# A change to a kernel

A Trainium2 kernel in Tile for eight cores. Each change is traced through the code before it is run; then its result is given, and at the end why.

## The inputs

From the reference program:

~~~python
D_MODEL = 1024
BATCH = 1
SEQ = 512
DEPTH = 1
CONV_GROUPS = 8
ATTN_HEADS = 8
HEAD_DIM = D_MODEL // (CONV_GROUPS + ATTN_HEADS)
CONV_WIDTH = CONV_GROUPS * HEAD_DIM
ATTN_WIDTH = ATTN_HEADS * HEAD_DIM
MIX_WIDTH = CONV_WIDTH + ATTN_WIDTH
IN_WIDTH = 3 * CONV_WIDTH + 3 * ATTN_WIDTH
CONV_K = 3
MOBA_BLOCK = 256
MOBA_TOPK = 3
ATTN_Q_CHUNK = 64
PEER_HEADS = 8
PEER_NKEYS = 128
PEER_N_EXPERTS = PEER_NKEYS * PEER_NKEYS
PEER_DKEY = 256
PEER_TOPK = 16
PEER_TOKEN_CHUNK = 128
NORM_EPS = 1e-6
NEG_INF = -1e30
kernel_name = "hybrid_conv_moba_peer_block"
_drawn_inputs = setup_float32
def setup_float32(seed: int = 0) -> dict:
    key = jax.random.key(0)
    ks = jax.random.split(key, 16)
    D = D_MODEL
    def nrm(k, shape, scale):
        return jax.random.normal(k, shape, jnp.float32) * scale
    return {
        "x": nrm(ks[0], (BATCH, SEQ, D), 1.0),
        "c": nrm(ks[1], (BATCH, D), 1.0),
        "ada_w": nrm(ks[2], (DEPTH, D, 6 * D), 0.5 * D ** -0.5),
        "ada_b": nrm(ks[3], (DEPTH, 6 * D), 0.02),
        "mix_pre_gain": 1.0 + nrm(ks[4], (DEPTH, D), 0.02),
        "mix_post_gain": 1.0 + nrm(ks[5], (DEPTH, D), 0.02),
        "w_in": nrm(ks[6], (DEPTH, D, IN_WIDTH), D ** -0.5),
        "conv_w": nrm(ks[7], (DEPTH, CONV_K, CONV_WIDTH), CONV_K ** -0.5),
        "group_gain": 1.0 + nrm(ks[8], (DEPTH, MIX_WIDTH), 0.02),
        "w_out": nrm(ks[9], (DEPTH, MIX_WIDTH, D), MIX_WIDTH ** -0.5),
        "ffn_pre_gain": 1.0 + nrm(ks[10], (DEPTH, D), 0.02),
        "ffn_post_gain": 1.0 + nrm(ks[11], (DEPTH, D), 0.02),
        "peer_wq": nrm(ks[12], (DEPTH, D, PEER_HEADS * PEER_DKEY), D ** -0.5),
        "peer_keys": nrm(ks[13], (DEPTH, PEER_HEADS, 2, PEER_NKEYS, PEER_DKEY // 2), (PEER_DKEY // 2) ** -0.5),
        "peer_u": nrm(ks[14], (DEPTH, PEER_N_EXPERTS, D), D ** -0.5),
        "peer_v": nrm(ks[15], (DEPTH, PEER_N_EXPERTS, D), D ** -0.5),
    }
def setup_float32(seed=0):
    import zlib
    import numpy as np
    out = dict(_drawn_inputs(seed))
    spreads = {}
    factors = {}
    for name, (base, spread) in spreads.items():
        noise = np.random.default_rng([zlib.crc32(name.encode()), seed]).standard_normal(out[name].shape)
        drawn = base * np.exp(spread * noise) if base else spread * noise
        out[name] = __import__('jax').numpy.asarray(drawn.astype(out[name].dtype))
    for name, factor in factors.items():
        out[name] = (out[name] * factor).astype(out[name].dtype)
    return out
def setup_inputs():
    return {k: jnp.asarray(v).astype(jnp.bfloat16) for k, v in setup_float32(0).items()}
~~~

## The kernel

This version passes the check below.

~~~python
import numpy as np
import ml_dtypes
from concourse import mybir
import concourse.bass as bass
FP = mybir.dt.float32
BF = mybir.dt.bfloat16
FR = mybir.dt.float32r
U32 = mybir.dt.uint32
AF = mybir.ActivationFunctionType
ALU = mybir.AluOpType
AX = mybir.AxisListType
GRP = [list(range(8))]
EPS = 1e-6
ALL = ("core_a", "core_b", "hbm")
def input_shard_spec():
    return {
        "x": (None, ALL, None),
        "peer_wq": (None, None, ALL),
        "peer_keys": (None, ALL, None, None, None),
        "peer_u": (None, ALL, None),
        "peer_v": (None, ALL, None),
    }
def _consts():
    p = np.arange(128)
    ident = np.eye(128)
    mask = np.where(p[None, :] <= p[:, None], 0.0, -1e30)
    blk = (p[:, None] // 64 == p[None, :] // 64).astype(np.float64)
    selb = np.zeros((128, 4, 64))
    for b in range(4):
        for m in range(64):
            j, bb = m // 4, m % 4
            if bb == b:
                selb[np.arange(8) * 16 + j, b, m] = 1.0
    same = (p[:, None] // 4 == p[None, :] // 4).astype(np.float64)
    return np.concatenate([ident, mask, blk, same, selb.reshape(128, 256)], axis=1).astype(ml_dtypes.bfloat16)
def kernel(tc, ins, outs):
    nc = tc.nc
    V, S, T, P, D = nc.vector, nc.scalar, nc.tensor, nc.gpsimd, nc.sync
    pid = nc.partition_id()
    PE, ACT, DVE = mybir.EngineType.PE, mybir.EngineType.Activation, mybir.EngineType.DVE
    def cc(stream, out, in_, **kw):
        with tc.collective(replica_groups=GRP, shared_outs=[out], sems=1, stream=stream) as c:
            (recv,) = c.sems
            inc = c.remote_dma_broadcast_einops(out, in_, remote_sem=recv, **kw)
            c.wait_inc(recv, inc, acquire=[out])
    def cc_many(stream, sends):
        with tc.collective(
            replica_groups=GRP, shared_outs=[o for o, _, _ in sends], sems=len(sends), stream=stream
        ) as c:
            inc = [
                c.remote_dma_broadcast_einops(o, i, remote_sem=r, **kw) for (o, i, kw), r in zip(sends, c.sems)
            ]
            for (o, _, _), r, n in zip(sends, c.sems, inc):
                c.wait_inc(r, n, acquire=[o])
    def gate(dma, on):
        tc.add_manual_dep(
            dma.ins, on.ins.name,
            mybir.DependencyInfo(mybir.DependencyClass.Sync, mybir.DependencyReason.DATA), reason="load order",
        )
    psp = tc.psum_pool(name="psum", bufs=6)
    ps = psp.__enter__()
    def bank(shape, dt=FP):
        return ps.tile(shape, dt, name="bank", tag="b")
    def ubank(shape, dt=FP):
        return ps.tile(shape, dt, name="ubank", tag="u", bufs=2)
    keepc = tc.sbuf_pool(name="keep", bufs=1)
    kp = keepc.__enter__()
    cst = kp.tile([128, 3 * 128 + 256], BF, name="cst")
    ident = kp.tile([128, 128], BF, name="ident")
    mask = cst[:, 0:128]
    selb = cst[:, 384:640].rearrange("p (b m) -> p b m", b=4)
    identf = kp.tile([128, 128], FP, name="identf")
    blk = cst[:, 128:256]
    ones = kp.tile([128, 128], BF, name="ones")
    samef = kp.tile([128, 128], FP, name="samef")
    io = kp.tile([128, 128, 16], BF, name="io")
    sel = kp.tile([128, 16], BF, name="sel")
    uv = [kp.tile([128, 2, 1024], BF, name=f"u{i}", tag=f"uv{i}") for i in range(8)]
    uT = kp.tile([128, 8, 2048], BF, name="uT", tag="uT")
    wqr = kp.tile([128, 8, 256], FR, name="wqr")
    kT = kp.tile([128, 2, 128], FR, name="kT")
    x1n = kp.tile([64, 4, 256], FP, name="x1n")
    gp2n = kp.tile([64, 256], FP, name="gp2n")
    x1 = kp.tile([128, 8, 64], FP, name="x1")
    h2b = [kp.tile([128, 4, 64], BF, name=f"h2b{h}") for h in range(2)]
    h2l = [kp.tile([128, 4, 64], BF, name=f"h2l{h}") for h in range(2)]
    h2bg = [kp.tile([128, 8, 4, 64], BF, name=f"h2bg{h}") for h in range(2)]
    h2lg = [kp.tile([128, 8, 4, 64], BF, name=f"h2lg{h}") for h in range(2)]
    gp2 = kp.tile([128, 8], FP, name="gp2")
    g2x = kp.tile([128, 2, 16, 4], FP, name="g2x")
    x1x = kp.tile([128, 2, 64, 4], FP, name="x1x")
    epsb = kp.tile([128, 1], FP, name="epsb")
    ctab = nc.inline_tensor(_consts(), name="ctab")
    mixc = tc.sbuf_pool(name="mix", bufs=1)
    mx = mixc.__enter__()
    ms = tc.manual_schedule(engines={PE, ACT, DVE, mybir.EngineType.SP, mybir.EngineType.Pool})
    ms.__enter__()
    vc = mx.tile([8, 128], BF, name="vc")
    va = mx.tile([56, 128], BF, name="va")
    vb = mx.tile([64, 128], BF, name="vb")
    rows = lambda ap: ap.rearrange("(a b) -> a b", b=128)
    xo = mx.tile([64, 1024], BF, name="xo")
    S.dma_start(out=vc[:], in_=rows(ins["c"][0]))
    S.dma_start(out=xo[:], in_=ins["x"][0])
    S.dma_start(out=ident[:], in_=ctab[:, 0:128])
    S.dma_start(out=va[0:8, :], in_=rows(ins["mix_pre_gain"][0]))
    S.dma_start(out=va[8:56, :], in_=rows(ins["ada_b"][0]))
    S.preload_act_table_set("natural_log_exp_and_others")
    V.memset(vb[:], 0.0)
    V.memset(epsb[:], EPS)
    V.memset(ones[:], 1.0)
    wadav = ins["ada_w"][0].rearrange("(k p) n -> p k n", p=128)
    wa = [mx.tile([128, 4, 256], BF, name=f"wa{h}") for h in range(2)]
    for h in range(2):
        D.dma_start(out=wa[h][:], in_=wadav[:, 4 * h : 4 * h + 4, bass.ds(pid * 256, 256)])
    wi = mx.tile([128, 8, 6, 64], BF, name="wi")
    winv = ins["w_in"][0].rearrange("(k p) (s r n) -> p k s r n", p=128, s=6, r=8)
    def wload(slot, sec):
        return D.dma_start(
            out=wi[:, :, slot, :], in_=winv[:, :, sec, bass.ds(pid, 1), :].rearrange("p k o n -> p k (o n)")
        )
    for slot, sec in ((1, 3), (3, 4), (0, 1), (2, 2)):
        wload(slot, sec)
    bulk = []
    def load(out, in_, on=None):
        d = D.dma_start(out=out, in_=in_)
        if len(bulk) > 2:
            gate(d, bulk[-3])
        if on is not None:
            gate(d, on)
        bulk.append(d)
    uview = ins["peer_u"][0].rearrange("(i p) d -> p i d", p=128)
    vview = ins["peer_v"][0].rearrange("(i p) d -> p i d", p=128)
    wb = mx.tile([128, 8, 512], BF, name="wb")
    wo = mx.tile([128, 8, 1024], BF, name="wo")
    wov = ins["w_out"][0].rearrange("(h r p) d -> h p r d", h=2, r=8)
    wq = mx.tile([128, 8, 256], BF, name="wq")
    keys = mx.tile([128, 2, 128], BF, name="keys")
    P.dma_start(out=vb[0:8, :], in_=rows(ins["mix_post_gain"][0]))
    P.dma_start(out=vb[8:16, :], in_=rows(ins["ffn_pre_gain"][0]))
    P.dma_start(out=vb[16:24, :], in_=rows(ins["ffn_post_gain"][0]))
    gg2 = ins["group_gain"][0].rearrange("(h r p) -> h r p", h=2, r=8)
    for h in range(2):
        P.dma_start(out=vb[24:32, h * 64 : (h + 1) * 64], in_=gg2[h])
    P.dma_start(out=vb[32:56, 0:64], in_=ins["conv_w"][0].rearrange("k (r p) -> (k r) p", r=8))
    P.iota(io[:], pattern=[[1, 128], [0, 16]], base=0, channel_multiplier=0, allow_small_or_imprecise_dtypes=True)
    P.tensor_copy(sel[:], ident[:, bass.ds(pid * 16, 16)])
    ups = {}
    def ut_t(i, bk):
        ups[i] = bk([128, 8, 128], BF)
        for k in range(8):
            T.transpose(ups[i][:, k, :], uv[i // 2][:, i % 2, k * 128 : (k + 1) * 128], ident[:])
    def ut_e(i, h, f):
        f(uT[:, h * 4 : h * 4 + 4, i * 128 : (i + 1) * 128], ups[i][:, h * 4 : h * 4 + 4, :])
    def ut(i, engs):
        ut_t(i, ubank)
        for h in range(2):
            ut_e(i, h, V.tensor_copy if engs[h] == "v" else S.copy)
    def warm(n, bk=ubank):
        wp = bk([128, 128])
        for _ in range(n):
            T.matmul(wp[:], ident[:], ident[:], start=True, stop=True)
    ss = mx.tile([64, 1], FP, name="ss")
    rs = mx.tile([64, 1], FP, name="rs")
    junk = mx.tile([64, 1024], BF, name="junk")
    xn = mx.tile([64, 1024], BF, name="xn")
    V.scalar_tensor_tensor(junk[:], xo[:], 1.0, xo[:], op0=ALU.mult, op1=ALU.mult, accum_out=ss[:])
    cps0 = ubank([128, 8], BF)
    T.transpose(cps0[:], vc[:], ident[0:8, 0:8])
    sg = mx.tile([128, 8], FP, name="sg")
    S.activation(sg[:], cps0[:], AF.Exp, scale=-1.0)
    S.activation(rs[:], ss[:], AF.Ln, scale=1.0 / 1024, bias=epsb[0:64])
    S.activation(rs[:], rs[:], AF.Exp, scale=-0.5)
    V.tensor_scalar_add(sg[:], sg[:], 1.0)
    V.reciprocal(sg[:], sg[:])
    V.tensor_mul(sg[:], cps0[:], sg[:])
    sc = mx.tile([128, 8, 2], BF, name="sc")
    V.tensor_copy(sc[:, :, 0], sg[:])
    V.tensor_sub(sc[:, :, 1], sg[:], sc[:, :, 0])
    V.tensor_scalar_mul(xn[:], xo[:], rs[:])
    def matvec(w, nb, name):
        mps = ubank([128, nb, 2])
        for i in range(nb):
            for k in range(8):
                T.matmul(mps[:, i, :], w(k)[:, i * 128 : (i + 1) * 128], sc[:, k, :], start=(k == 0), stop=(k == 7))
        mown = mx.tile([128, nb], FP, name=name)
        return mown, V.tensor_reduce(mown[:], mps[:], axis=AX.X, op=ALU.add)
    warm(19)
    m1o, m1i = matvec(lambda k: wa[k // 4][:, k % 4], 2, "m1o")
    xnT = [bank([128, 4, 64], BF) for _ in range(2)]
    for k in range(8):
        T.transpose(xnT[k // 4][:, k % 4, :], xn[:, k * 128 : (k + 1) * 128], ident[0:64, 0:64])
    xTo = [mx.tile([128, 4, 64], BF, name=f"xTo{h}") for h in range(2)]
    hT = [mx.tile([128, 8, 4, 64], BF, name=f"hT{h}") for h in range(2)]
    V.tensor_copy(xTo[0][:], xnT[0][:])
    S.copy(xTo[1][:], xnT[1][:])
    V.tensor_copy(identf[:], ident[:])
    mod1 = mx.tile([128, 16], FP, name="mod1")
    mod2 = mx.tile([128, 32], FP, name="mod2")
    cc_many(
        "m",
        [(mod1[:].rearrange("p (r i) -> p r i", r=8), m1o[:], dict(repeat="R p i -> S p R i"))]
        + [
            (
                hT[h][:].rearrange("p r k m -> p r (k m)"), xTo[h][:].rearrange("p k m -> p (k m)"),
                dict(repeat="R p f -> S p R f"),
            )
            for h in range(2)
        ],
    )
    vps = ubank([128, 56], BF)
    T.transpose(vps[:], va[:], ident[0:56, 0:56])
    vT = mx.tile([128, 56], FP, name="vT")
    V.tensor_copy(vT[:], vps[:])
    warm(24, bank)
    vps2 = ubank([128, 64], BF)
    T.transpose(vps2[:], vb[:], ident[0:64, 0:64])
    vT2 = mx.tile([128, 64], FP, name="vT2")
    ggo = mx.tile([128, 1], FP, name="ggo")
    dcw = mx.tile([64, 3, 64], FR, name="dcw")
    cwo = mx.tile([64, 3], FP, name="cwo")
    a1 = mx.tile([128, 8], FP, name="a1")
    shb = mx.tile([128, 8], BF, name="shb")
    bia = mx.tile([128, 3], FP, name="bia")
    bq = mx.tile([128, 1], FP, name="bq")
    wis = [mx.tile([128, 4, 64], BF, name=f"wis{k}") for k in range(8)]
    wit = [mx.tile([128, 2, 64], BF, name=f"wit{k}") for k in range(8)]
    V.tensor_add(mod1[:, 8:16], mod1[:, 8:16], vT[:, 16:24])
    a1i = V.scalar_tensor_tensor(a1[:], mod1[:, 8:16], 1.0, vT[:, 0:8], op0=ALU.add, op1=ALU.mult)
    V.tensor_add(shb[:], mod1[:, 0:8], vT[:, 8:16])
    bps = ubank([128, 3])
    def bias(m):
        for k in range(8):
            T.matmul(
                bps[:, m : m + 1], wi[:, k, 2 * m : 2 * m + 2, :].rearrange("p a n -> p (a n)"), shb[:, k : k + 1],
                start=(k == 0), stop=(k == 7),
            )
    for m in range(2):
        bias(m)
    for k in range(8):
        if k in (3, 6):
            S.activation(wis[k][:], wi[:, k, 0:4, :], AF.Copy, scale=a1[:, k : k + 1])
        else:
            V.tensor_scalar_mul(wis[k][:], wi[:, k, 0:4, :], a1[:, k : k + 1])
    V.tensor_copy(bia[:, 0:2], bps[:, 0:2])
    V.tensor_scalar_mul(bq[:], bia[:, 0:1], 0.125)
    v2i = V.tensor_copy(vT2[:], vps2[:])
    for k in range(3):
        P.tensor_copy(cwo[:, k : k + 1], vT2[0:64, bass.ds(pid + 32 + k * 8, 1)])
    P.tensor_copy(ggo[:], vT2[:, bass.ds(pid + 24, 1)])
    pt = [bank([128, 512]) for _ in range(3)]
    def proj(m, k):
        return T.matmul(
            pt[m][:].rearrange("p (r n) -> p r n", r=8),
            (wis[k][:, 2 * m : 2 * m + 2] if m < 2 else wit[k][:]).rearrange("p a n -> p (a n)"), hT[k // 4][:, :, k % 4, :], start=(k == 0), stop=(k == 7),
        )
    for h in range(2):
        for m in (1, 0):
            for k in range(4 * h, 4 * h + 4):
                proj(m, k)
    for slot, sec in ((5, 5), (4, 0)):
        gate(wload(slot, sec), a1i)
    load(cst[:], ctab[:, 128:768], on=a1i)
    load(keys[:], ins["peer_keys"][0, 0].rearrange("s n k -> n s k"))
    load(wq[:], ins["peer_wq"][0].rearrange("(k p) n -> p k n", p=128))
    for h in range(2):
        load(wb[:, :, h * 256 : (h + 1) * 256], wadav[:, :, bass.ds(pid * 512 + (2048 + h * 256), 256)])
    for g in range(2):
        for h in range(2):
            load(wo[h * 64 : (h + 1) * 64, g * 4 : g * 4 + 4, :], wov[h, :, g * 4 : g * 4 + 4, :])
    qs = [mx.tile([128, 128 * (3 - 2 * h)], BF, name=f"qs{h}") for h in range(2)]
    gcs = mx.tile([64, 512], FP, name="gcs")
    gbs = mx.tile([64, 512], FP, name="gbs")
    ks = mx.tile([128, 512], BF, name="ks")
    vs = mx.tile([128, 4, 64], BF, name="vs")
    def wscale(k, e):
        e.tensor_scalar(wit[k][:], wi[:, k, 4:6, :], a1[:, k : k + 1], None, op0=ALU.mult)
    V.tensor_scalar_add(ks[64:128, :], pt[1][64:128, :], bia[64:128, 1:2])
    for k in (0, 5, 1, 6, 2, 7, 3, 4):
        wscale(k, V if k < 5 else P)
    S.activation(qs[1][64:128, :], pt[0][64:128, 384:512], AF.Identity, scale=0.125, bias=bq[64:128])
    S.activation(qs[0][64:128, :], pt[0][64:128, 0:384], AF.Identity, scale=0.125, bias=bq[64:128])
    S.activation(gcs[:], pt[0][0:64, :], AF.Identity, bias=bia[0:64, 0:1])
    for k in range(3):
        P.tensor_scalar(dcw[:, k, :], ident[0:64, 0:64], cwo[:, k : k + 1], None, op0=ALU.mult)
    P.tensor_copy(samef[:], cst[:, 256:384])
    e64 = mx.tile([128, 64], FP, name="e64")
    P.memset(e64[:], 64.0 * EPS)
    epsc = mx.tile([128, 1], FP, name="epsc")
    P.memset(epsc[:], 0.0)
    P.memset(epsc[0:64, :], EPS)
    dz = mx.tile([128, 4, 128], BF, name="dz")
    P.memset(dz[:], 0.0)
    P.tensor_copy(wqr[:], wq[:])
    sps_ = {}
    def smask(i):
        sps_[i] = (bank if i else ubank)([128, 512])
        T.matmul(sps_[i][:, i * 128 : (i + 1) * 128], ident[:], mask, start=True, stop=False)
    def score(i):
        n = (i + 1) * 128
        qi = qs[1][64:128, :] if i == 3 else qs[0][64:128, i * 128 : n]
        if i:
            T.matmul(sps_[i][:, 0 : i * 128], qi, ks[64:128, 0 : i * 128], start=False, stop=False)
        T.matmul(sps_[i][:, i * 128 : n], qi, ks[64:128, i * 128 : n], start=False, stop=True)
    for i in (3, 2, 1, 0):
        smask(i)
    proj(2, 0)
    for i in (3, 2, 1, 0):
        score(i)
    bias(2)
    for k in range(1, 8):
        proj(2, k)
    vT_ = mx.tile([128, 512], BF, name="vT_")
    vp = ubank([128, 4, 64], BF)
    def vtr():
        for t in range(4):
            T.transpose(vp[:, t, :], vT_[64:128, t * 128 : (t + 1) * 128], ident[64:128, 64:128])
    u = mx.tile([64, 514], FR, name="uconv")
    V.memset(u[:, 0:2].bitcast(FP), 0.0)
    nbs, zs, pes, pts, yps = {}, {}, {}, {}, {}
    def smax(i):
        n = (i + 1) * 128
        nb = mx.tile([128, 1], FP, name=f"nb{i}")
        V.tensor_reduce(nb[:], sps_[i][:, 0:n], axis=AX.X, op=ALU.max, negate=True)
        nbs[i] = nb
    def sexp(i):
        n = (i + 1) * 128
        pe = mx.tile([128, 512], BF, name=f"pe{i}")
        z = mx.tile([128, 1], FP, name=f"z{i}")
        S.activation(pe[:, 0:n], sps_[i][:, 0:n], AF.Exp, bias=nbs[i][:], accum_out=z[:])
        zs[i] = z
        pes[i] = pe
    def sdz(i):
        P.tensor_scalar(dz[:, i, 64:128], e64[:], zs[i][:], zs[i][:], op0=ALU.mult, op1=ALU.mult)
    ptp = {}
    def spt(i):
        pp = bank([128, 512], BF)
        for b in range(i + 1):
            T.transpose(pp[:, b * 128 : (b + 1) * 128], pes[i][:, b * 128 : (b + 1) * 128], ident[:])
        ptp[i] = pp
    def sptc(i, eng):
        n = (i + 1) * 128
        pt_ = mx.tile([128, 512], BF, name=f"pts{i}")
        (S.copy if eng == "s" else V.tensor_copy)(pt_[:, 0:n], ptp[i][:, 0:n])
        pts[i] = pt_
    def spv(i):
        h, o = i // 2, i % 2 * 128
        if h not in yps:
            yps[h] = bank([128, 256])
        for b in range(i + 1):
            T.matmul(
                yps[h][64:128, o : o + 128], vs[:, b, :], pts[i][:, b * 128 : (b + 1) * 128], start=(b == 0), stop=(b == i)
            )
    sq = mx.tile([128, 512], BF, name="sq")
    rg = mx.tile([128, 512], FP, name="rgn")
    yn = mx.tile([128, 512], BF, name="yn")
    gps_ = {}
    def yconv(h):
        c = slice(h * 256, (h + 1) * 256)
        V.tensor_mul(yps[h][0:64, :], cps[0:64, c], gbs[:, c])
    def gnorm_a(h):
        S.activation(sq[:, h * 256 : (h + 1) * 256], yps[h][:], AF.Square)
    def gnorm_z(h):
        gp = bank([128, 256])
        for j in range(2):
            T.matmul(gp[:, j * 128 : (j + 1) * 128], dz[:, 2 * h + j, :], ident[:], start=j == 0, stop=False)
        gps_[h] = gp
    def gnorm_m(h):
        T.matmul(gps_[h][:], blk, sq[:, h * 256 : (h + 1) * 256], start=False, stop=True)
    def gnorm_r(h):
        c = slice(h * 256, (h + 1) * 256)
        S.activation(rg[:, c], gps_[h][:], AF.Ln, scale=1.0 / 64, bias=epsc[:])
        S.activation(rg[:, c], rg[:, c], AF.Exp, scale=-0.5)
    def gnorm_y(h):
        c = slice(h * 256, (h + 1) * 256)
        return V.scalar_tensor_tensor(yn[:, c], yps[h][:], ggo[:], rg[:, c], op0=ALU.mult, op1=ALU.mult)
    def conv():
        cps = bank([128, 512])
        for k in range(3):
            T.matmul(cps[0:64, :], dcw[:, k, :], u[:, k : k + 512], start=(k == 0), stop=(k == 2))
        return cps
    smax(3)
    sexp(3)
    smax(2)
    sexp(2)
    smax(1)
    smax(0)
    V.scalar_tensor_tensor(u[:, 2:514], pt[1][0:64, :], bia[0:64, 1:2], gcs[:], op0=ALU.add, op1=ALU.mult)
    V.tensor_copy(bia[:, 2:3], bps[:, 2:3])
    spt(3)
    sexp(1)
    sptc(3, "v")
    S.activation(vT_[64:128, :], pt[2][64:128, :], AF.Identity, bias=bia[64:128, 2:3])
    cps = conv()
    vtr()
    spt(2)
    spt(1)
    V.tensor_copy(vs[:], vp[:])
    sexp(0)
    sptc(2, "v")
    S.activation(gbs[:], pt[2][0:64, :], AF.Identity, bias=bia[0:64, 2:3])
    spt(0)
    sptc(1, "v")
    sptc(0, "s")
    for i in (3, 2, 1, 0):
        sdz(i)
    spv(3)
    spv(2)
    yconv(1)
    spv(1)
    spv(0)
    yconv(0)
    m2o, _ = matvec(lambda k: wb[:, k], 4, "m2o")
    gnorm_z(1)
    gnorm_z(0)
    gnorm_a(1)
    gnorm_m(1)
    gnorm_a(0)
    gnorm_r(1)
    gnorm_m(0)
    gnorm_y(1)
    gnorm_r(0)
    yni = gnorm_y(0)
    yr = mx.tile([128, 8, 64], BF, name="yr")
    cc_many(
        "y",
        [
            (mod2[:].rearrange("p (r i) -> p r i", r=8), m2o[:], dict(repeat="R p i -> S p R i")),
            (yr[:], yn[:], dict(rearrange="R p (S f) -> S p R f")),
        ],
    )
    for i in range(4):
        load(uv[i][:], uview[:, 2 * i : 2 * i + 2, :], on=yni if i == 0 else None)
    kps = ubank([128, 2, 128], BF)
    for s in range(2):
        T.transpose(kps[:, s, :], keys[:, s, :], ident[:])
    xop = bank([128, 8, 64], BF)
    for k in range(8):
        T.transpose(xop[:, k, :], xo[:, k * 128 : (k + 1) * 128], ident[0:64, 0:64])
    warm(42)
    V.tensor_copy(kT[:], kps[:])
    S.copy(x1[:], xop[:])
    V.tensor_add(mod2[:], mod2[:], vT[:, 24:56])
    g1, sh2, sc2, g2 = (mod2[:, s * 8 : s * 8 + 8] for s in range(4))
    gp1 = mx.tile([128, 8], FP, name="gp1")
    V.tensor_mul(gp1[:], g1, vT2[:, 0:8])
    a2 = mx.tile([128, 8], FP, name="a2")
    V.scalar_tensor_tensor(a2[:], sc2, 1.0, vT2[:, 8:16], op0=ALU.add, op1=ALU.mult)
    V.tensor_mul(gp2[:], g2, vT2[:, 16:24])
    H = [slice(0, 4), slice(4, 8)]
    ops = [bank([128, 4, 64]) for _ in range(2)]
    s2 = [[mx.tile([128, 4, 64], BF, name=f"sqc{n}{h}") for h in range(2)] for n in range(2)]
    rr = [mx.tile([128, 64], FP, name=f"rc{n}") for n in range(2)]
    bc = lambda a, h: a[:, H[h]].unsqueeze(2).to_broadcast([128, 4, 64])
    rb = lambda r: r[:, None, :].to_broadcast([128, 4, 64])
    t1 = mx.tile([128, 8, 64], FP, name="t1")
    t2 = mx.tile([128, 8, 64], FP, name="t2")
    t3 = mx.tile([128, 8, 64], FP, name="t3")
    for h in range(2):
        for k in range(4):
            for r in range(8):
                kk = h * 4 + k
                T.matmul(ops[h][:, k, :], wo[:, r, kk * 128 : (kk + 1) * 128], yr[:, r, :], start=(r == 0), stop=(r == 7))
        S.activation(s2[0][h][:], ops[h][:], AF.Square)
        V.tensor_tensor(t1[:, H[h]], ops[h][:], bc(gp1, h), op=ALU.mult)
    sp1 = bank([128, 64])
    for k in range(8):
        T.matmul(sp1[:], ones[:], s2[0][k // 4][:, k % 4, :], start=(k == 0), stop=(k == 7))
    S.activation(rr[0][:], sp1[:], AF.Ln, scale=1.0 / 1024, bias=epsb[:])
    S.activation(rr[0][:], rr[0][:], AF.Exp, scale=-0.5)
    for i in range(3):
        ut_t(i, ubank if i < 2 else bank)
    ut_e(0, 0, S.copy)
    sp2 = bank([128, 64])
    for e, c in ((V, slice(0, 5)), (P, slice(5, 8))):
        e.tensor_tensor(
            t1[:, c], t1[:, c], rr[0][:, None, :].to_broadcast([128, c.stop - c.start, 64]), op=ALU.mult
        )
    for h in range(2):
        V.tensor_tensor(x1[:, H[h]], x1[:, H[h]], t1[:, H[h]], op=ALU.add)
        S.activation(s2[1][h][:], x1[:, H[h]], AF.Square)
        for k in range(4):
            T.matmul(sp2[:], ones[:], s2[1][h][:, k, :], start=(h == 0 and k == 0), stop=(h == 1 and k == 3))
    for h in range(2):
        V.tensor_tensor(t2[:, H[h]], x1[:, H[h]], bc(a2, h), op=ALU.mult)
    for h in range(2):
        ut_e(1, h, V.tensor_copy)
    S.activation(rr[1][:], sp2[:], AF.Ln, scale=1.0 / 1024, bias=epsb[:])
    S.activation(rr[1][:], rr[1][:], AF.Exp, scale=-0.5)
    for i in range(3, 8):
        ut_t(i, bank)
    ut_e(0, 1, S.copy)
    for i in range(2, 6):
        for h in range(2):
            ut_e(i, h, S.copy)
    for h in range(2):
        V.tensor_tensor(t2[:, H[h]], t2[:, H[h]], rb(rr[1]), op=ALU.mult)
        V.tensor_tensor(h2b[h][:], t2[:, H[h]], bc(sh2, h), op=ALU.add)
    for h in range(2):
        V.tensor_tensor(t3[:, H[h]], t2[:, H[h]], bc(sh2, h), op=ALU.add)
        V.tensor_tensor(h2l[h][:], t3[:, H[h]], h2b[h][:], op=ALU.subtract)
    for i in range(6, 8):
        for h in range(2):
            ut_e(i, h, V.tensor_copy)
    cc_many(
        "b",
        [
            (
                dst[h][:].rearrange("p r k m -> p r (k m)"), src[h][:].rearrange("p k m -> p (k m)"),
                dict(repeat="R p f -> S p R f"),
            )
            for dst, src in ((h2bg, h2b), (h2lg, h2l))
            for h in range(2)
        ],
    )
    mixc.__exit__(None, None, None)
    ffnc = tc.sbuf_pool(name="ffn", bufs=1, reuse_waits="tile")
    fx = ffnc.__enter__()
    vw = [kp.tile([128, 2, 1024], BF, name=f"vw{i}", tag=f"uv{i}") for i in range(8)]
    def vload(i, on=None):
        load(vw[i][:], vview[:, 2 * i : 2 * i + 2, :], on=on)
    ge = [fx.tile([128, n, 512], BF, name=f"ge{n}") for n in (12, 4)]
    abk = {}
    def amat_k(i, h):
        if h == 0:
            abk[i] = bank([128, 512])
        for k in range(4 * h, 4 * h + 4):
            T.matmul(
                abk[i][:].rearrange("p (r m) -> p r m", r=8), uT[:, k, i * 128 : (i + 1) * 128], h2bg[h][:, :, k % 4, :],
                start=(k == 0), stop=(k == 7),
            )
    def gelu(i):
        S.activation(ge[i // 12][:, i % 12, :], abk[i][:], AF.Gelu_apprx_tanh)
    def amat(i):
        amat_k(i, 0)
        amat_k(i, 1)
        gelu(i)
    h2p = [fx.tile([128, 512], FR, name=f"h2p{k}") for k in range(8)]
    qT = [fx.tile([128, 512], FR, name=f"qT{s}") for s in range(2)]
    def repack(k, eng):
        h = k // 4
        return eng.tensor_tensor(
            h2p[k][:].rearrange("p (r m) -> p r m", r=8), h2bg[h][:, :, k % 4, :], h2lg[h][:, :, k % 4, :], op=ALU.add
        )
    qps = []
    def qproj(k):
        if k == 0:
            qps.extend(bank([128, 512]) for _ in range(2))
        for s in range(2):
            T.matmul(qps[s][:], wqr[:, k, s * 128 : (s + 1) * 128], h2p[k][:], start=(k == 0), stop=(k == 6))
    def qevac():
        for s, f in ((0, S.copy), (1, V.tensor_copy)):
            f(
                qT[s][:].rearrange("p (q r j) -> p q r j", q=4, r=8),
                qps[s][:].rearrange("p (r q j) -> p q r j", r=8, q=4),
            )
    v1 = fx.tile([128, 4, 2, 16], FP, name="v1")
    i16 = fx.tile([128, 4, 2, 16], U32, name="i16")
    cand = fx.tile([128, 4, 80], FP, name="cand")
    t16 = fx.tile([128, 4, 16], FP, name="t16")
    p16 = fx.tile([128, 4, 16], U32, name="p16")
    spb = {}
    def scores(q):
        spb[q] = bank([128, 256])
        for s in range(2):
            T.matmul(
                spb[q][:, s * 128 : (s + 1) * 128], qT[s][:, q * 128 : (q + 1) * 128], kT[:, s, :], start=True, stop=True
            )
    def topk(h):
        tmp = fx.tile([128, 4, 128], FP, name="tmp")
        tmc = fx.tile([128, 2, 80], FP, name="tmc")
        sides = [(2 * h + j, s, spb[2 * h + j][:, s * 128 : (s + 1) * 128]) for j in range(2) for s in range(2)]
        for j in range(2):
            for n, (q, s, src) in list(enumerate(sides))[2 * j : 2 * j + 2]:
                V.max(v1[:, q, s, 0:8], src)
            for n, (q, s, src) in list(enumerate(sides))[2 * j : 2 * j + 2]:
                V.match_replace(tmp[:, n], v1[:, q, s, 0:8], src, -3e38)
            for n, (q, s, src) in list(enumerate(sides))[2 * j : 2 * j + 2]:
                V.max(v1[:, q, s, 8:16], tmp[:, n])
            for n, (q, s, src) in list(enumerate(sides))[2 * j : 2 * j + 2]:
                V.max_index(i16[:, q, s, 0:8], v1[:, q, s, 0:8], src)
                V.max_index(i16[:, q, s, 8:16], v1[:, q, s, 8:16], tmp[:, n])
        qq = (2 * h, 2 * h + 1)
        for q in qq:
            a, b = v1[:, q, 0, :], v1[:, q, 1, :]
            V.tensor_tensor(
                cand[:, q, 0:64].rearrange("p (i j) -> p i j", i=8),
                a[:, 0:8].unsqueeze(2).to_broadcast([128, 8, 8]), b[:, None, 0:8].to_broadcast([128, 8, 8]), op=ALU.add,
            )
            V.tensor_scalar_add(cand[:, q, 64:72], b[:, 8:16], a[:, 0:1])
            V.tensor_scalar_add(cand[:, q, 72:80], a[:, 8:16], b[:, 0:1])
        for q in qq:
            V.max(t16[:, q, 0:8], cand[:, q, :])
        for q in qq:
            V.match_replace(tmc[:, q % 2], t16[:, q, 0:8], cand[:, q, :], -3e38)
        for q in qq:
            V.max(t16[:, q, 8:16], tmc[:, q % 2])
        for q in qq:
            V.max_index(p16[:, q, 0:8], t16[:, q, 0:8], cand[:, q, :])
            V.max_index(p16[:, q, 8:16], t16[:, q, 8:16], tmc[:, q % 2])
    rT = [fx.tile([128, 2, 3, 16], BF, name=f"rT{h}") for h in range(2)]
    def lookup(h):
        qq = slice(2 * h, 2 * h + 2)
        sm = lambda name, dt=FP: fx.tile([128, 2, 16], dt, name=name, bufs=2)
        te, rt = sm("te"), fx.tile([128, 3, 2, 16], BF, name="rt", bufs=2)
        zz = fx.tile([128, 2], FP, name="zz", bufs=2)
        V.tensor_tensor(te[:], t16[:, qq], t16[:, qq, 0:1].to_broadcast([128, 2, 16]), op=ALU.subtract)
        th, tr_ = sm("th"), sm("tr")
        S.activation(th[:], te[:], AF.Tanh, scale=0.5)
        hi, lo, hf, lf, m9, m8 = sm("hi", U32), sm("lo", U32), sm("hf"), sm("lf"), sm("m9"), sm("m8")
        V.tensor_single_scalar(hi[:], p16[:, qq], 3, op=ALU.logical_shift_right)
        V.tensor_single_scalar(lo[:], p16[:, qq], 7, op=ALU.bitwise_and)
        V.tensor_copy(hf[:], hi[:])
        V.tensor_copy(lf[:], lo[:])
        ij = fx.tile([128, 2, 2, 16], BF, name="ij", bufs=2)
        ib = fx.tile([128, 2, 2, 16], BF, name="ib", bufs=2)
        V.tensor_single_scalar(m9[:], hf[:], 9.0, op=ALU.is_equal)
        V.tensor_scalar(m8[:], hf[:], 8.0, 8.0, op0=ALU.is_equal, op1=ALU.mult)
        V.scalar_tensor_tensor(ij[:, 1], hf[:], 9.0, lf[:], op0=ALU.is_lt, op1=ALU.mult)
        V.scalar_tensor_tensor(m9[:], lf[:], 8.0, m9[:], op0=ALU.add, op1=ALU.mult)
        V.scalar_tensor_tensor(hf[:], hf[:], 8.0, hf[:], op0=ALU.is_lt, op1=ALU.mult)
        V.tensor_tensor(ij[:, 1], ij[:, 1], m8[:], op=ALU.add)
        V.tensor_copy(ib[:].rearrange("p s q k -> p q s k"), i16[:, qq])
        V.tensor_tensor(ij[:, 0], hf[:], m9[:], op=ALU.add)
        eq = fx.tile([128, 4, 16, 16], BF, name="eq")
        f4 = lambda t_: t_[:].rearrange("p s q k -> p (s q) k")
        V.tensor_tensor(
            eq[:], io[:, None, 0:16, :].to_broadcast([128, 4, 16, 16]),
            f4(ij).unsqueeze(2).to_broadcast([128, 4, 16, 16]), op=ALU.is_equal,
        )
        V.tensor_tensor(eq[:], eq[:], f4(ib).unsqueeze(3).to_broadcast([128, 4, 16, 16]), op=ALU.mult)
        with nc.allow_low_precision(reason="small integers, one nonzero term"):
            V.tensor_reduce(
                rt[:, 0:2].rearrange("p f q k -> p (f q) k"), eq[:].rearrange("p a m k -> p a k m"), axis=AX.X, op=ALU.add
            )
        V.tensor_scalar(tr_[:], th[:], -1.0, 1.0, op0=ALU.mult, op1=ALU.add)
        V.reciprocal(tr_[:], tr_[:])
        V.scalar_tensor_tensor(te[:], th[:], 1.0, tr_[:], op0=ALU.add, op1=ALU.mult)
        V.tensor_reduce(zz[:], te[:], axis=AX.X, op=ALU.add)
        V.reciprocal(zz[:], zz[:])
        V.tensor_tensor(rt[:, 2], te[:], zz[:].unsqueeze(2).to_broadcast([128, 2, 16]), op=ALU.mult)
        rg8 = fx.tile([128, 8, 96], BF, name=f"rg8{h}")
        send = (rg8[:], rt[:].rearrange("p f q k -> p (f q k)"), dict(repeat="R p f -> S p R f"))
        return rg8, send
    rgps = {}
    def unpack_a(h, rg8):
        rgps[h] = fx.tile([128, 6, 8, 16], BF, name="rgp", bufs=2)
        S.copy(rgps[h][:].rearrange("p a r k -> p r a k"), rg8[:].rearrange("p r (a k) -> p r a k", a=6))
    def unpack_b(h):
        rps = ubank([128, 6, 16])
        for a in range(6):
            T.matmul(rps[:, a, :], rgps[h][:, a].rearrange("p r k -> p (r k)"), sel[:], start=True, stop=True)
        S.copy(rT[h][:].rearrange("p q f j -> p f q j"), rps[:].rearrange("p (f q) j -> p f q j", q=2))
    ohs, gos, grs, ws, yrs, tail = {}, {}, {}, {}, {}, []
    def onehot(q):
        oh = fx.tile([128, 2, 128, 16], BF, name="oh", bufs=2)
        ohs[q] = oh
        brd = lambda f: rT[q // 2][:, q % 2, f, :][:, None, :].to_broadcast([128, 128, 16])
        V.tensor_tensor(oh[:, 0], io[:], brd(0), op=ALU.is_equal)
        V.tensor_tensor(oh[:, 0], oh[:, 0], brd(2), op=ALU.mult)
        V.tensor_tensor(oh[:, 1], io[:], brd(1), op=ALU.is_equal)
    def gpart(q, j4, sends=()):
        if j4 == 0:
            gos[q] = fx.tile([128, 128, 16], BF, name="go", bufs=2)
        gps = ubank([128, 4, 128])
        for jj in range(4):
            j = j4 * 4 + jj
            T.matmul(gps[:, jj, :], ohs[q][:, 1, :, j], ohs[q][:, 0, :, j], start=True, stop=True)
        S.copy(gos[q][:, :, j4 * 4 : j4 * 4 + 4].rearrange("p i j -> p j i"), gps[:])
        if j4 == 3:
            gr = fx.tile([128, 8, 256], BF, name="gr", bufs=2)
            gsend = (gr[:], gos[q][:].rearrange("p (s i) j -> p s (i j)", s=8), dict(rearrange="R p S f -> S p R f"))
            cc_many("g", [*sends, gsend])
            grs[q] = gr
    def wmul(q, h):
        if h == 0:
            ws[q] = [fx.tile([128, n * 8, 16], BF, name=f"ws{n}", bufs=2) for n in (12, 4)]
        i0, n = (0, 12) if h == 0 else (12, 4)
        V.tensor_tensor(
            ws[q][h][:].rearrange("p (i r) j -> p i r j", r=8),
            ge[h][:].rearrange("p i (r m) -> p i r m", r=8)[:, :, :, q * 16 : (q + 1) * 16],
            grs[q][:].rearrange("p r (i j) -> p i r j", i=16)[:, i0 : i0 + n], op=ALU.mult,
        )
    def ymat(q, extra=()):
        extra = list(extra)
        W = [w[:].rearrange("p (i r) j -> p i (r j)", r=8) for w in ws[q]]
        ysd = tail[0][:, 0, q, :]
        for h in range(2):
            for c0, n in ((512, 256), (768, 256)) if q == 3 and h == 1 else ((h * 512, 512),):
                yp = bank([128, 512])
                for i in range(16):
                    T.matmul(
                        yp[:, 0:n], W[i // 12][:, i % 12], vw[i // 2][:, i % 2, c0 : c0 + n],
                        start=(i == 0), stop=(i == 15),
                    )
                    if i % 4 == 3 and extra:
                        extra.pop(0)()
                S.copy(ysd[:, c0 : c0 + n], yp[:, 0:n])
            if q == 3:
                c = slice(h * 512, (h + 1) * 512)
                cc("so"[h], tail[0][:, 1, q, c], ysd[:, c], rearrange="R (S j) f -> S (R j) f")
        yrs[q] = tail[0][:, 1, q, :]
        if q < 3:
            cc("s", yrs[q], ysd, rearrange="R (S j) f -> S (R j) f")
    outv = outs[0][0].rearrange("(r q j) (b n) -> q (j b) r n", r=8, q=4, b=4)
    fqs = {}
    def store_a(q):
        fps = bank([64, 256])
        for b in range(4):
            fi = T.matmul(
                fps[:], selb[:, b, :], yrs[q][:, b * 256 : (b + 1) * 256], start=(b == 0), stop=(b == 3)
            )
        fq = fx.tile([64, 256], FP, name="fq", bufs=2)
        f2 = fx.tile([64, 1], FP, name="f2", bufs=2)
        S.activation(fq[:], fps[:], AF.Square, accum_out=f2[:])
        fqs[q] = (fps, fq, f2)
        return fi
    def og(q):
        return tail[0][0:64, 2:4].rearrange("p a q n -> p (a q n)")[:, q * 2048 : (q + 1) * 2048].rearrange(
            "p (r n) -> p r n", r=8
        )
    def store_b(q):
        fps, fq, f2 = fqs[q]
        tps_ = bank([64, 1])
        T.matmul(tps_[:], samef[0:64, 0:64], f2[:], start=True, stop=True)
        r = fx.tile([64, 1], FP, name="fr", bufs=2)
        S.activation(r[:], tps_[:], AF.Ln, scale=1.0 / 1024, bias=epsb[0:64])
        S.activation(r[:], r[:], AF.Exp, scale=-0.5)
        V.scalar_tensor_tensor(fq[:], fps[:], r[:], gp2n[:], op0=ALU.mult, op1=ALU.mult)
        oq = fx.tile([64, 256], BF, name="oq", bufs=2)
        V.tensor_tensor(oq[:], fq[:], x1n[:, q, :], op=ALU.add)
        cc("o", og(q), oq[:], repeat="R p n -> S p R n")
    def out(q):
        return D.dma_start(out=outv[q], in_=og(q))
    S.preload_act_table_set("gelu_apprx_tanh_and_others")
    vg = repack(0, V)
    for k, e in ((2, P), (1, V), (3, P)):
        repack(k, e)
    for k, e in ((4, V), (7, P), (5, V), (6, V)):
        repack(k, e)
    for i in range(4, 8):
        load(uv[i][:], uview[:, 2 * i : 2 * i + 2, :], on=vg if i == 4 else None)
    for i in range(8):
        vload(i)
    P.tensor_copy(
        g2x[:].rearrange("p e j b -> p j b e"),
        gp2[:].rearrange("p (b e) -> p b e", e=2)[:, None].to_broadcast([128, 16, 4, 2]),
    )
    for e in range(2):
        P.tensor_copy(x1x[:, e], x1[:].rearrange("p (b e) m -> p e m b", e=2)[:, e])
    G = lambda q, j4: (lambda: gpart(q, j4))
    for i in range(3):
        amat_k(i, 0)
    amat_k(0, 1)
    gelu(0)
    for k in (0, 1, 2, 3, 4, 5, 7, 6):
        qproj(k)
    qevac()
    amat_k(1, 1)
    gelu(1)
    scores(0)
    amat_k(2, 1)
    gelu(2)
    scores(1)
    topk(0)
    amat(3)
    scores(2)
    scores(3)
    ut(8, "ss")
    amat(4)
    ut(9, "ss")
    rg0, r0 = lookup(0)
    cc_many("r", [r0])
    topk(1)
    amat(5)
    ut(10, "ss")
    amat(6)
    ut(11, "ss")
    amat(7)
    unpack_a(0, rg0)
    amat(8)
    unpack_b(0)
    onehot(0)
    ut(12, "ss")
    amat(9)
    ut(13, "ss")
    amat(10)
    ut(14, "ss")
    gpart(0, 0)
    rg1, r1 = lookup(1)
    amat_k(11, 0)
    gpart(0, 1)
    amat_k(11, 1)
    gelu(11)
    ut(15, "ss")
    gpart(0, 2)
    amat_k(12, 0)
    gpart(0, 3, [r1])
    amat_k(12, 1)
    gelu(12)
    onehot(1)
    amat(13)
    unpack_a(1, rg1)
    amat_k(14, 0)
    amat_k(14, 1)
    gelu(14)
    unpack_b(1)
    gpart(1, 0)
    amat_k(15, 0)
    gpart(1, 1)
    amat_k(15, 1)
    gelu(15)
    gpart(1, 2)
    wmul(0, 0)
    gpart(1, 3)
    onehot(2)
    S.preload_act_table_set("natural_log_exp_and_others")
    wmul(0, 1)
    tail.append(kp.tile([128, 4, 4, 1024], BF, name="tail", tag="uT"))
    fp_ = bank([64, 2, 128])
    for e in range(2):
        T.transpose(fp_[:, e, :], g2x[:, e].rearrange("p j b -> p (j b)"), identf[:])
    S.copy(gp2n[:].rearrange("p (e n) -> p e n", e=2), fp_[:])
    for h in range(2):
        xp = bank([64, 2, 2, 128])
        for qq in range(2):
            for e in range(2):
                T.transpose(
                    xp[:, qq, e], x1x[:, e, (2 * h + qq) * 16 : (2 * h + qq + 1) * 16].rearrange("p j b -> p (j b)"),
                    identf[:],
                )
        S.copy(x1n[:, 2 * h : 2 * h + 2].rearrange("p q (e n) -> p q e n", e=2), xp[:])
    onehot(3)
    for h in range(2):
        wmul(1, h)
    nop = lambda: None
    SA = lambda q: (lambda: store_a(q))
    SB = lambda q: (lambda: (store_b(q), out(q) if q < 2 else None))
    ymat(0, [nop, G(2, 0), G(2, 1), G(2, 2), G(2, 3)])
    for h in range(2):
        wmul(2, h)
    ymat(1, [nop, G(3, 0), G(3, 1), G(3, 2), G(3, 3), SA(0), SB(0)])
    for h in range(2):
        wmul(3, h)
    ymat(2, [nop, nop, nop, SA(1), SB(1)])
    ymat(3, [nop, nop, nop, SA(2), SB(2)])
    fi = store_a(3)
    gate(out(2), fi)
    store_b(3)
    out(3)
    ms.__exit__(None, None, None)
    ffnc.__exit__(None, None, None)
    keepc.__exit__(None, None, None)
    psp.__exit__(None, None, None)
~~~

## The check

Each version is built for the chip and then run in the instruction-level simulator with its race detector on. The run must end, and the outputs must be finite and agree with the reference within bounds. A version can fail by a data race, a semaphore race, a deadlock, NaN or inf, wrong values, a read of memory that it has not written, or a refusal by the build. The simulator fills memory that was never written with NaN and refuses most reads of bytes that still belong to an earlier tile. Tile gives a tile its slot at its first write; tiles of one tag take their slots in the order in which the code first writes them, while other ready work may be reordered; a deadlock over slots is found when the kernel is built.

## Change 1, to the kernel above

~~~diff
--- before.py
+++ after.py
@@ -447,6 +447,8 @@
     a2 = mx.tile([128, 8], FP, name="a2")
     V.scalar_tensor_tensor(a2[:], sc2, 1.0, vT2[:, 8:16], op0=ALU.add, op1=ALU.mult)
     V.tensor_mul(gp2[:], g2, vT2[:, 16:24])
+    for e in range(2):
+        V.tensor_copy(g2x[:, e], gp2[:, None, e::2].to_broadcast([128, 16, 4]))
     H = [slice(0, 4), slice(4, 8)]
     ops = [bank([128, 4, 64]) for _ in range(2)]
     s2 = [[mx.tile([128, 4, 64], BF, name=f"sqc{n}{h}") for h in range(2)] for n in range(2)]
@@ -471,6 +473,10 @@
     for i in range(3):
         ut_t(i, ubank if i < 2 else bank)
     ut_e(0, 0, S.copy)
+    fp_ = bank([64, 2, 128])
+    for e in range(2):
+        T.transpose(fp_[:, e, :], g2x[:, e].rearrange("p j b -> p (j b)"), identf[:])
+    S.copy(gp2n[:].rearrange("p (e n) -> p e n", e=2), fp_[:])
     sp2 = bank([128, 64])
     for e, c in ((V, slice(0, 5)), (P, slice(5, 8))):
         e.tensor_tensor(
@@ -489,6 +495,16 @@
     S.activation(rr[1][:], rr[1][:], AF.Exp, scale=-0.5)
     for i in range(3, 8):
         ut_t(i, bank)
+    xps = []
+    for h in range(2):
+        xp = ubank([64, 2, 2, 128])
+        for qq in range(2):
+            for e in range(2):
+                c = slice((2 * h + qq) * 16, (2 * h + qq + 1) * 16)
+                T.transpose(xp[:, qq, e], x1x[:, e, c].rearrange("p j b -> p (j b)"), identf[:])
+        xps.append(xp)
+    for e in range(2):
+        S.copy(x1x[:, e], x1[:, e::2, :].rearrange("p b m -> p m b"))
     ut_e(0, 1, S.copy)
     for i in range(2, 6):
         for h in range(2):
@@ -502,6 +518,8 @@
     for i in range(6, 8):
         for h in range(2):
             ut_e(i, h, V.tensor_copy)
+    for h in range(2):
+        V.tensor_copy(x1n[:, 2 * h : 2 * h + 2].rearrange("p q (e n) -> p q e n", e=2), xps[h][:])
     cc_many(
         "b",
         [
@@ -685,25 +703,26 @@
         extra = list(extra)
         W = [w[:].rearrange("p (i r) j -> p i (r j)", r=8) for w in ws[q]]
         ysd = tail[0][:, 0, q, :]
-        for h in range(2):
-            for c0, n in ((512, 256), (768, 256)) if q == 3 and h == 1 else ((h * 512, 512),):
-                yp = bank([128, 512])
-                for i in range(16):
-                    T.matmul(
-                        yp[:, 0:n], W[i // 12][:, i % 12], vw[i // 2][:, i % 2, c0 : c0 + n],
-                        start=(i == 0), stop=(i == 15),
-                    )
-                    if i % 4 == 3 and extra:
-                        extra.pop(0)()
-                S.copy(ysd[:, c0 : c0 + n], yp[:, 0:n])
-            if q == 3:
-                c = slice(h * 512, (h + 1) * 512)
-                cc("so"[h], tail[0][:, 1, q, c], ysd[:, c], rearrange="R (S j) f -> S (R j) f")
         yrs[q] = tail[0][:, 1, q, :]
+        a2a = dict(rearrange="R (S j) f -> S (R j) f")
+        cols = ((0, 512), (512, 512)) if q < 3 else ((0, 512), (512, 256), (768, 256))
+        for c0, n in cols:
+            yp = bank([128, 512])
+            for i in range(16):
+                T.matmul(
+                    yp[:, 0:n], W[i // 12][:, i % 12], vw[i // 2][:, i % 2, c0 : c0 + n],
+                    start=(i == 0), stop=(i == 15),
+                )
+                if i % 4 == 3 and extra:
+                    extra.pop(0)()
+            S.copy(ysd[:, c0 : c0 + n], yp[:, 0:n])
         if q < 3:
-            cc("s", yrs[q], ysd, rearrange="R (S j) f -> S (R j) f")
+            cc_many("s", [(yrs[q], ysd, a2a)])
+        else:
+            sends = [(yrs[q][:, c0 : c0 + n], ysd[:, c0 : c0 + n], a2a) for c0, n in cols]
+            cc_many("s", [sends[0], osend[2], *sends[1:]])
     outv = outs[0][0].rearrange("(r q j) (b n) -> q (j b) r n", r=8, q=4, b=4)
-    fqs = {}
+    fqs, osend = {}, {}
     def store_a(q):
         fps = bank([64, 256])
         for b in range(4):
@@ -713,23 +732,24 @@
         fq = fx.tile([64, 256], FP, name="fq", bufs=2)
         f2 = fx.tile([64, 1], FP, name="f2", bufs=2)
         S.activation(fq[:], fps[:], AF.Square, accum_out=f2[:])
-        fqs[q] = (fps, fq, f2)
+        fg = fx.tile([64, 256], FP, name="fg", bufs=2)
+        V.tensor_tensor(fg[:], fps[:], gp2n[:], op=ALU.mult)
+        fqs[q] = (fg, f2)
         return fi
     def og(q):
         return tail[0][0:64, 2:4].rearrange("p a q n -> p (a q n)")[:, q * 2048 : (q + 1) * 2048].rearrange(
             "p (r n) -> p r n", r=8
         )
     def store_b(q):
-        fps, fq, f2 = fqs[q]
+        fg, f2 = fqs[q]
         tps_ = bank([64, 1])
         T.matmul(tps_[:], samef[0:64, 0:64], f2[:], start=True, stop=True)
         r = fx.tile([64, 1], FP, name="fr", bufs=2)
         S.activation(r[:], tps_[:], AF.Ln, scale=1.0 / 1024, bias=epsb[0:64])
         S.activation(r[:], r[:], AF.Exp, scale=-0.5)
-        V.scalar_tensor_tensor(fq[:], fps[:], r[:], gp2n[:], op0=ALU.mult, op1=ALU.mult)
         oq = fx.tile([64, 256], BF, name="oq", bufs=2)
-        V.tensor_tensor(oq[:], fq[:], x1n[:, q, :], op=ALU.add)
-        cc("o", og(q), oq[:], repeat="R p n -> S p R n")
+        V.scalar_tensor_tensor(oq[:], fg[:], r[:], x1n[:, q, :], op0=ALU.mult, op1=ALU.add)
+        osend[q] = (og(q), oq[:], dict(repeat="R p n -> S p R n"))
     def out(q):
         return D.dma_start(out=outv[q], in_=og(q))
     S.preload_act_table_set("gelu_apprx_tanh_and_others")
@@ -742,12 +762,6 @@
         load(uv[i][:], uview[:, 2 * i : 2 * i + 2, :], on=vg if i == 4 else None)
     for i in range(8):
         vload(i)
-    P.tensor_copy(
-        g2x[:].rearrange("p e j b -> p j b e"),
-        gp2[:].rearrange("p (b e) -> p b e", e=2)[:, None].to_broadcast([128, 16, 4, 2]),
-    )
-    for e in range(2):
-        P.tensor_copy(x1x[:, e], x1[:].rearrange("p (b e) m -> p e m b", e=2)[:, e])
     G = lambda q, j4: (lambda: gpart(q, j4))
     for i in range(3):
         amat_k(i, 0)
@@ -814,28 +828,23 @@
     wmul(0, 0)
     gpart(1, 3)
     onehot(2)
+    wmul(0, 1)
     S.preload_act_table_set("natural_log_exp_and_others")
-    wmul(0, 1)
     tail.append(kp.tile([128, 4, 4, 1024], BF, name="tail", tag="uT"))
-    fp_ = bank([64, 2, 128])
-    for e in range(2):
-        T.transpose(fp_[:, e, :], g2x[:, e].rearrange("p j b -> p (j b)"), identf[:])
-    S.copy(gp2n[:].rearrange("p (e n) -> p e n", e=2), fp_[:])
-    for h in range(2):
-        xp = bank([64, 2, 2, 128])
-        for qq in range(2):
-            for e in range(2):
-                T.transpose(
-                    xp[:, qq, e], x1x[:, e, (2 * h + qq) * 16 : (2 * h + qq + 1) * 16].rearrange("p j b -> p (j b)"),
-                    identf[:],
-                )
-        S.copy(x1n[:, 2 * h : 2 * h + 2].rearrange("p q (e n) -> p q e n", e=2), xp[:])
     onehot(3)
     for h in range(2):
         wmul(1, h)
     nop = lambda: None
     SA = lambda q: (lambda: store_a(q))
-    SB = lambda q: (lambda: (store_b(q), out(q) if q < 2 else None))
+    def send(q):
+        cc_many("o", [osend[q]])
+        out(q)
+    def SB(q):
+        def f():
+            store_b(q)
+            if q < 2:
+                send(q)
+        return f
     ymat(0, [nop, G(2, 0), G(2, 1), G(2, 2), G(2, 3)])
     for h in range(2):
         wmul(2, h)
@@ -847,7 +856,7 @@
     fi = store_a(3)
     gate(out(2), fi)
     store_b(3)
-    out(3)
+    send(3)
     ms.__exit__(None, None, None)
     ffnc.__exit__(None, None, None)
     keepc.__exit__(None, None, None)
~~~

### Trace

1. The hunks, in order.
   - After `V.tensor_mul(gp2[:], ...)`: two DVE copies fill `g2x` from `gp2` (keep pool, FP).
   - After `ut_e(0, 0, S.copy)`: `fp_` (tag `b`, [64,2,128] FP, 1 KiB), two transposes, ACT copy to `gp2n`.
   - After `ut_t(3..7)`: `xp` twice (tag `u`, [64,2,2,128] FP), eight transposes reading `x1x`, then two ACT copies writing `x1x` from `x1`.
   - After the last `ut_e`: two DVE copies from `xps[h]` to `x1n`.
   - `ymat`: flat loop over `cols`, with the q=3 sends gathered into one `cc_many("s", ...)` that also carries `osend[2]`.
   - `store_a`: adds `fg` (ffn pool, bufs=2). `store_b`: one fused op, which stores `osend[q]` instead of sending.
   - The old Pool copies to `g2x` and `x1x`, and the late transposes, are removed.
   - `wmul(0, 1)` moves above the table preload. `send(q)` joins the "o" collective and `out(q)`. The last call is `send(3)`.

2. `g2x` first. `V.tensor_copy(g2x[:, e], gp2[:, None, e::2].to_broadcast([128, 16, 4]))`: `gp2` has 8 columns, `e::2` gives 4, and the output `g2x[:, e]` is [128,16,4]. Element (j,b) is `gp2[:, 2b+e]`, the same mapping as the removed `(b e)` rearrange. `gp2` is written by the DVE line just above. Since this is a same-engine read-after-write, the Trainium skill's Vector page says the pipeline drain does not make it safe and a semaphore is needed. The operands are tracked tiles, and Tile generates those waits from their access history. Closed.

3. `fp_` transposes read `g2x[:, e]` as [128,64] and write [64,128] FP. `identf` is written by `V.tensor_copy(identf[:], ident[:])` before the "m" collective. `gp2n[:, e*128+n]` receives the transpose. Row j*4+b and column e*128+p correspond to feature (2b+e)*128+p, which matches b*256+e*128+p. Closed for values.

4. Tag `b` has six slots. Its tiles around this point are `ops[0]`, `ops[1]`, `sp1`, `ups[2]`, `fp_`, `sp2`, `ups[3..7]`. At `ups[7]` the live set is `ups[2..7]`, exactly six, provided `sp2` and `fp_` are released. `fp_` is released by `S.copy(gp2n...)`, and `sp2` by the Ln activation into `rr[1]`. On ACT both stand before `ut_e(0, 1, S.copy)`, and neither needs `ups[7]`. PE can wait there and ACT still advances. Closed.

5. Who writes `x1x` before its first read? The new block runs as:
   `T.transpose(xp[:, qq, e], x1x[:, e, c].rearrange("p j b -> p (j b)"), identf[:])`
   for h=0, qq=0, e=0 with c=0:16; then e=1; then qq=1 with c=16:32; the last trip is h=1, qq=1, e=1 with c=48:64. Only afterwards stands
   `S.copy(x1x[:, e], x1[:, e::2, :].rearrange("p b m -> p m b"))`.
   The old writers, `P.tensor_copy(x1x[:, e], ...)`, are deleted, and they stood later still. No other line writes `x1x`: its declaration `x1x = kp.tile([128, 2, 64, 4], FP, name="x1x")` only names it.

6. Could the ACT copy be reordered ahead of the transposes? Dependencies follow trace order. The transpose is recorded first as a reader, and the copy comes later as a writer. The relation is write-after-read, so the copy must follow the read. `ms` also holds PE and ACT in manual order. The data that should be transposed therefore never reaches the eight transposes. All of them read bytes that nothing has written, from a tile whose slot is given only at its first write. This holds on every schedule.

7. Slots of tag `u` at the same place. `ups[0]` and `ups[1]` hold the two slots. `ups[1]` is released by the two DVE copies `ut_e(1, h, V.tensor_copy)`. `ups[0]` still has a reader, `ut_e(0, 1, S.copy)`, which stands behind the ACT copies to `x1x`. One `xp` may take the slot of `ups[1]`, but the other needs that of `ups[0]` or of the first `xp`. The ACT copy of `x1x[:, e]` waits for all readers of that half, the other `xp`'s transposes included. If the other `xp` waits for the slot of `ups[0]`, PE waits for `ut_e(0, 1)`, which sits on ACT behind a copy that waits for PE. If the builder lets the unwritten read through, this is a cycle. It grows from the same inverted order: with the copies first, ACT would go on to `ut_e(0, 1)`.

8. `x1n` copies: `V.tensor_copy(x1n[:, 2h:2h+2]..., xps[h][:])`, input [64,2,2,128], output q, e, n of the same counts. The size and layout fit, but the contents come from step 5. `x1` itself is final by then, because its DVE adds stand above.

9. `ymat` for q=3: `cols` gives 512, 256, 256. After 16 matmuls each, `extra` pops at i=3,7,11,15, giving nop, nop, nop, `SA(2)`, then `SB(2)` in the second block. `store_b(2)` writes `osend[2]` before the q=3 send reads it. `SB(2)` sends nothing itself, as `if q < 2` excludes it. `gate(out(2), fi)` follows later, and `out(2)` reads `og(2)`, acquired in the "s" collective. `osend` is defined after `ymat` but before any call. Closed.

10. `sends` has three slices plus `osend[2]`, four destinations with four semaphores, and each is awaited with its own count. The slices of `tail[0][:, 1, 3, :]` are disjoint. `store_a(3)` reads all 1024 columns after them. Closed.

11. `store_a`: `V.tensor_tensor(fg[:], fps[:], gp2n[:], op=ALU.mult)` has one PSUM input and one SBUF input. That is legal, since the Trainium skill's PSUM page allows at most one PSUM tensor input. ACT also reads `fps`, in the same bank. That page says two such reads at once raise a collision. Tile serializes same-bank pairs of different engines within a tensor. Closed. `fg` adds 2 KiB per partition in a pool with `mix` already gone, a small growth.

12. `store_b`: `fg*r + x1n` with scalar `r` [64,1] equals the former two ops. `fq` is now only a junk output. Order: `send(0)` follows `store_b(0)`, and `send(3)` follows `store_b(3)`. `wmul(0, 1)` precedes the `tail` tile that takes tag `uT`. It reads `ge` and `grs`, not `uT`. Closed.

13. Weighing. The read of `x1x` ahead of its only writer is certain on every schedule and is met first in trace order. The cycle of step 7 is the rival and shows only if the unwritten read is tolerated during the build. The printed lines do not settle which message comes out first. The forecast is a failure by reading memory never written, with deadlock as the second possibility.

Verdict before the run: it reads memory that it has not written, or goes out of bounds (chance of passing: 2 in 100).

### Result

The version produced NaN or inf.

~~~text
concourse.bass_interp.WorkerFailure: Worker process crashed during simulation: 1 (exit code 1), 2 (exit code 1), 3 (exit code 1), 4 (exit code 1), 5 (exit code 1), 6 (exit code 1), 7 (exit code 1), 8 (exit code 1)
Worker 1 raised bass_rust.NonfiniteError: ubank_841 has 32768 nan elements, 100%
(The other workers' errors are in this exception's `raised`, and on stderr.)
~~~

## Trying a fix

Step 5 found it: `ubank_841` is likely an `xp`, whose 64·2·2·128 = 32768 elements are all NaN, transposed from unwritten `x1x`. The repair must fill `x1x` before its eight readers, so the two `S.copy` lines move above them.

~~~diff
--- before.py
+++ after.py
@@ -496,4 +496,6 @@
     for i in range(3, 8):
         ut_t(i, bank)
+    for e in range(2):
+        S.copy(x1x[:, e], x1[:, e::2, :].rearrange("p b m -> p m b"))
     xps = []
     for h in range(2):
@@ -504,6 +506,4 @@
                 T.transpose(xp[:, qq, e], x1x[:, e, c].rearrange("p j b -> p (j b)"), identf[:])
         xps.append(xp)
-    for e in range(2):
-        S.copy(x1x[:, e], x1[:, e::2, :].rearrange("p b m -> p m b"))
     ut_e(0, 1, S.copy)
     for i in range(2, 6):
~~~

The copies read the final `x1` and become the writers on which the transposes wait. ACT then reaches `ut_e(0, 1, S.copy)` without waiting for an `xp`, so both slots of tag `u` come free and the ring of step 7 is gone. Tag `b` is untouched. The remaining risk lies in what the NaN hid: the four-send collective on "s" and the moved "o" sends. Their destinations are disjoint, and `osend[2]` is set before use. Chance of passing: 85 in 100.

The patched version passed the check.

The pass confirms that write-before-read order removes the NaN and that the send changes pass too; it was not run on a chip. `vp` and `kps` also have 32768 elements, but change 1 touched neither them nor their inputs. Only the moved copies differ between the failing and the passing version, so `ubank_841` was an `xp`. The patch cures the fault and keeps the early transposes and the ACT copies. Both hunks ran only together. The forecast's "the ring of step 7 is gone" names a ring that the failing version's build never reported. The old Pool copies, raised above the transposes, would also supply the data, but that is untested.

## Why change 1 failed

The check states the deciding rule: memory never written holds NaN. A read is supplied only by a write that stands before it in the code. In the passing kernel the Pool copies to `x1x` stood well before the late transposes and protected them.

A chip would be harmed too. `x1n` would be built from whatever bytes lay in `x1x`, and `store_b` adds `x1n` to the output, so the residual would be wrong. Not run on a chip.

The trace in hindsight. Steps 5 and 6 held: they found the deciding order. The simulator let the read through and stopped on the NaN it produced, so the forecast's form, a refused read, did not occur.

Step 7 predicted that, with the read let through, "this is a cycle". A deadlock over slots is found when the kernel is built, and the build raised none, so that prediction failed. In the patched version ACT reaches `ut_e(0, 1, S.copy)` without waiting for the new transposes, so that cycle cannot form. Step 13's doubt, which message comes first, is settled as NaN.

To carry over. When a change moves a transpose of a staging tile earlier and replaces its writer, find the new writer in trace order and confirm that it stands before the first read. A copy written just below the reads becomes a write-after-read and supplies them nothing.
